# A change to a kernel

A Trainium2 kernel in Tile. Each change is traced through the code before it is run; then its result is given, and at the end why.

## The inputs

From the reference program:

~~~python
D_MODEL = 1024
BATCH = 1
SEQ = 512
DEPTH = 2
ATTN_HEADS = 16
ATTN_KV_HEADS = 4
ATTN_GROUP = ATTN_HEADS // ATTN_KV_HEADS
ATTN_HEAD_DIM = 64
ATTN_Q_DIM = ATTN_HEADS * ATTN_HEAD_DIM
ATTN_KV_DIM = ATTN_KV_HEADS * ATTN_HEAD_DIM
ATTN_IN_DIM = ATTN_Q_DIM + 2 * ATTN_KV_DIM
WINDOW = 128
ATTN_BLOCK = 128
ROPE_DIM = ATTN_HEAD_DIM // 4
ROPE_THETA = 500000.0
GDN_QK_HEADS = 8
GDN_V_HEADS = 16
GDN_HEAD_K = 128
GDN_HEAD_V = 128
GDN_CONV = 4
GDN_CHUNK = 64
GDN_KEY_DIM = GDN_QK_HEADS * GDN_HEAD_K
GDN_VAL_DIM = GDN_V_HEADS * GDN_HEAD_V
GDN_QKV_DIM = 2 * GDN_KEY_DIM + GDN_VAL_DIM
GDN_IN_DIM = GDN_QKV_DIM + GDN_VAL_DIM + 2 * GDN_V_HEADS
D_FF = 3 * D_MODEL
FFN_CONV = 3
N_ATTN_LAYERS = (DEPTH + 1) // 2
N_GDN_LAYERS = DEPTH // 2
EPS = 1e-6
kernel_name = "hybrid_swa_sink_gdn_convffn"
~~~

The reference program's inputs, by name, type and shape:

~~~text
x: float32 [1, 512, 1024]
positions: int32 [1, 512]
mixer_norm: float32 [2, 1024]
ffn_norm: float32 [2, 1024]
attn_w_in: float32 [1, 1024, 1536]
attn_q_gain: float32 [1, 64]
attn_k_gain: float32 [1, 64]
attn_sinks: float32 [1, 16]
attn_w_out: float32 [1, 1024, 1024]
gdn_w_in: float32 [1, 1024, 6176]
gdn_conv: float32 [1, 4, 4096]
gdn_a_log: float32 [1, 16]
gdn_dt_bias: float32 [1, 16]
gdn_norm: float32 [1, 128]
gdn_w_out: float32 [1, 2048, 1024]
ffn_w_up: float32 [2, 1024, 6144]
ffn_conv: float32 [2, 3, 3072]
ffn_conv_b: float32 [2, 3072]
ffn_w_down: float32 [2, 3072, 1024]
~~~

## The kernel

This version passes the check below. Parts that the changes do not touch are left out, as marked.

~~~python
import heapq
from contextlib import ExitStack
import numpy as np
import concourse.bass as bass
import concourse.tile as tile
from concourse import bacc, mybir
from concourse.bass_utils import run_bass_kernel_spmd
F32 = mybir.dt.float32
F32R = mybir.dt.float32r
I32 = mybir.dt.int32
AF = mybir.ActivationFunctionType
ALU = mybir.AluOpType
AX = mybir.AxisListType
P = 128
T = 512
NB = 4
D = 1024
KT = 8
EPS = 1e-6
def layout(x, positions, mixer_norm, ffn_norm, attn_w_in, attn_q_gain, attn_k_gain, attn_sinks,
           attn_w_out, gdn_w_in, gdn_conv, gdn_a_log, gdn_dt_bias, gdn_norm, gdn_w_out,
           ffn_w_up, ffn_conv, ffn_conv_b, ffn_w_down):
    c = np.ascontiguousarray
    a = {}
    a["xT"] = c(x[0].T.reshape(KT, P, T))
    a["up"] = c(ffn_w_up.reshape(2, KT, P, 2, 24, P).transpose(0, 4, 3, 2, 1, 5)).reshape(2, 24, 2, P, 1024)
    a["down"] = c(ffn_w_down.reshape(2, 3, 8, P, 8, P).transpose(0, 1, 4, 3, 2, 5)).reshape(2, 3, 8, P, 1024)
    cols = []
    cols.append(mixer_norm.reshape(2, KT, P).transpose(2, 0, 1).reshape(P, 16))
    cols.append(ffn_norm.reshape(2, KT, P).transpose(2, 0, 1).reshape(P, 16))
    cols.append(ffn_conv.reshape(2, 3, 24, P).transpose(3, 0, 2, 1).reshape(P, 144))
    cols.append(gdn_conv[0].reshape(4, 32, P).transpose(2, 1, 0).reshape(P, 128))
    cols.append(gdn_norm[0].reshape(P, 1))
    cols.append(ffn_conv_b.reshape(2, 24, P).transpose(2, 0, 1).reshape(P, 48))
    w = attn_w_in[0]
    w = np.concatenate([w[:, 1024:1280], w[:, :512], w[:, 1280:], w[:, 512:1024]], axis=1)
    a["win"] = c(w.reshape(2, 4, P, 6, 256).transpose(3, 0, 2, 1, 4)).reshape(6, 2, P, 1024)
    wo = attn_w_out[0].reshape(2, 2, 4, 64, D).transpose(0, 2, 1, 3, 4).reshape(KT, P, KT, P)
    a["wout"] = c(wo.reshape(2, 4, P, KT, P).transpose(0, 3, 2, 1, 4)).reshape(2, KT, P, 512)
    a["rows"] = c(np.concatenate([attn_q_gain[0], attn_k_gain[0], attn_sinks[0]]))
    a["pos"] = c(positions[0].reshape(NB, P).T)
# ... lines 42 to 44 left out
    a["cols"] = c(np.concatenate(cols, axis=1))
    w = gdn_w_in[0].reshape(KT, P, -1).transpose(1, 0, 2)
    a["gin"] = c(w[:, :, :6144].reshape(P, KT, 48, P).transpose(2, 0, 1, 3)).reshape(48, P, 1024)
    a["gba"] = c(w[:, :, 6144:]).reshape(P, KT * 32)
    a["gout"] = c(gdn_w_out[0].reshape(2, 8, P, KT, P).transpose(0, 3, 2, 1, 4)).reshape(2, KT, P, 1024)
    a["grow"] = c(np.concatenate([gdn_a_log[0], gdn_dt_bias[0]]))
    a["tri"] = c(np.triu(np.ones((P, P), np.float32)))
    a["low"] = np.where(np.arange(P)[None] < np.arange(P)[:, None], -1e30, 0.0).astype(np.float32)
    a["ident"] = np.eye(P, dtype=np.float32)
    return a
C_MIX, C_FFN, C_FCONV, C_GCONV, C_GN, C_FB, C_END = 0, 16, 32, 176, 304, 305, 353
class Builder:
    def __init__(self, tc, ctx, ins, out):
        self.tc, self.nc, self.ins, self.out = tc, tc.nc, ins, out
        pool = lambda name, bufs, **kw: ctx.enter_context(tc.tile_pool(name=name, bufs=bufs, **kw))
        self.const = pool("const", 1)
        self.wp = pool("wp", 3)
        self.big = pool("big", 36)
        self.tmp = pool("tmp", 8)
        self.small = pool("small", 3)
        self.gx = pool("gx", 1)
        self.ps = pool("ps", 8, space=bass.MemoryType.PSUM)
        self.aux = tc.nc.sync
        self.queue, self.now, self.seq = [], 0, 0
        self.dram = pool("dram", 1, space=bass.MemoryType.DRAM)
        nc = self.nc
        self.cols = self.const.tile([P, C_END], F32, name="cols")
        self.ident = self.const.tile([P, P], F32, name="ident")
        self.ones = self.const.tile([P, 1], F32, name="ones")
        nc.vector.memset(self.ones, 1.0)
    def spawn(self, gen, delay=0):
        self.seq += 1
        heapq.heappush(self.queue, (self.now + delay, self.seq, gen))
    def pump(self):
        self.now += 1
        while self.queue and self.queue[0][0] <= self.now:
            gen = heapq.heappop(self.queue)[2]
            try:
                self.spawn(gen, next(gen) or 1)
            except StopIteration:
                pass
    def until(self, done):
        while not done():
            assert self.queue
            self.pump()
    def drain(self):
        while self.queue:
            self.pump()
    def psum(self):
        return self.ps.tile([P, 512], F32, tag="ps", name="ps")
    def t2(self, dt=F32):
        return self.tmp.tile([P, T], dt, tag="t2", name="t2")
    def a2(self, dt=F32R):
        return self.big.tile([P, T], dt, tag="a2", name="a2")
    def col(self, i):
        return self.cols[:, i:i + 1]
    def weight(self, src, cols=1024, parts=1):
        nc = self.nc
        raw = self.wp.tile([P, 1024], F32, tag="raw", name="raw")
        hi = self.wp.tile([P, 1024], F32R, tag="whi", name="whi")
        lo = self.wp.tile([P, 1024], F32R, tag="wlo", name="wlo")
        w = cols // parts
        for i in range(parts):
            s = slice(i * w, (i + 1) * w)
            nc.sync.dma_start(raw[:, s], src[:, s])
            nc.scalar.copy(hi[:, s], raw[:, s])
            nc.vector.tensor_tensor(lo[:, s], raw[:, s], hi[:, s].bitcast(F32), op=ALU.subtract)
        return hi, lo
    def split(self, src, hi, lo):
        nc = self.nc
        nc.scalar.copy(hi, src)
        nc.vector.tensor_tensor(lo, src, hi.bitcast(F32), op=ALU.subtract)
    def mm3(self, ps, w, x, first, last):
        mm = self.nc.tensor.matmul
        mm(ps, w[0], x[0], start=first, stop=False)
        mm(ps, w[0], x[1], start=False, stop=False)
        mm(ps, w[1], x[0], start=False, stop=last)
    def dense(self, ps, hi, lo, x, n=KT, w=P, grain=2):
        for k in range(n):
            s = slice(k * w, (k + 1) * w)
            self.mm3(ps, (hi[:, s], lo[:, s]), x[k], k == 0, k == n - 1)
            if k % grain == grain - 1:
                self.pump()
    def rsqrt(self, y, x, n):
        nc = self.nc
        t = self.small.tile([P, 64], F32, tag="nt", name="nt")[:, :n]
        nc.vector.tensor_scalar(t.bitcast(I32), x.bitcast(I32), 1, None, op0=ALU.logical_shift_right)
        nc.vector.tensor_scalar(y.bitcast(I32), t.bitcast(I32), -1.0, float(0x5F3759DF), op0=ALU.mult, op1=ALU.add)
        nc.vector.tensor_scalar(x, x, -0.5, None, op0=ALU.mult)
        for _ in range(3):
            nc.vector.tensor_tensor(t, y, y, op=ALU.mult)
            nc.vector.tensor_tensor(t, t, x, op=ALU.mult)
            nc.vector.scalar_tensor_tensor(y, t, 1.5, y, op0=ALU.add, op1=ALU.mult)
    def norm_tile(self, h, m, gain):
        self.norm_square(h, m)
        self.norm_split(h, m, gain)
    def norm_square(self, h, m):
        nc = self.nc
        if m == 0:
            self.acc = self.t2()
            nc.scalar.activation(self.acc, h, AF.Square)
        else:
            sq = self.t2()
            nc.scalar.activation(sq, h, AF.Square)
            nc.vector.tensor_tensor(self.acc, self.acc, sq, op=ALU.add)
    def norm_split(self, h, m, gain):
        nc = self.nc
        if m == 0:
            self.u = []
        hi, lo = self.a2(), self.a2()
        g = self.col(gain + m)
        nc.scalar.activation(hi, h, AF.Copy, scale=g)
        nc.vector.scalar_tensor_tensor(lo, h, g, hi.bitcast(F32), op0=ALU.mult, op1=ALU.subtract)
        self.u.append((hi, lo))
    def norm_end(self):
        nc = self.nc
        acc, self.bc = self.acc, None
        yield 1
        ps = self.psum()
        for t in range(NB):
            nc.tensor.matmul(ps[:, t:t + 1], acc[:, t * P:(t + 1) * P], self.ones, start=True, stop=True)
        v = self.small.tile([P, NB], F32, tag="rv", name="rv")
        nc.vector.tensor_scalar(v, ps[:, :NB], 1.0 / D, EPS, op0=ALU.mult, op1=ALU.add)
        r = self.small.tile([P, NB], F32, tag="rc", name="rc")
# ... lines 169 to 174 left out
        bc = self.tmp.tile([P, T], F32, tag="rbc", name="rbc", bufs=1)
        nc.scalar.copy(bc, pb)
        self.rc, self.bc = r, bc
    def normalise(self, h, m, gain):
        nc = self.nc
        t = self.t2()
        nc.vector.tensor_tensor(t, h, self.bc, op=ALU.mult)
        hi, lo = self.a2(), self.a2()
        g = self.col(gain + m)
        nc.scalar.activation(hi, t, AF.Copy, scale=g)
        nc.vector.scalar_tensor_tensor(lo, t, g, hi.bitcast(F32), op0=ALU.mult, op1=ALU.subtract)
        self.u.append((hi, lo))
    def ffn(self, l, h, after):
        nc = self.nc
        u = self.u
        for third in range(3):
            act = []
            for j in range(third * 8, third * 8 + 8):
                gu = []
                for b in range(2):
                    hi, lo = self.weight(self.ins["up"][l, j, b])
                    ps = self.psum()
                    self.dense(ps, hi, lo, u)
                    gu.append(ps)
                cw = C_FCONV + l * 72 + j * 3
                g, y = self.t2(), self.t2()
                self.until(lambda: self.bc is not None)
                nc.vector.tensor_tensor(g, gu[0], self.bc, op=ALU.mult)
                nc.scalar.activation(y, g, AF.Identity, bias=self.col(C_FB + l * 24 + j), scale=self.col(cw + 2))
                nc.vector.scalar_tensor_tensor(y[:, 1:], g[:, :T - 1], self.col(cw + 1), y[:, 1:], op0=ALU.mult, op1=ALU.add)
                nc.vector.scalar_tensor_tensor(y[:, 2:], g[:, :T - 2], self.col(cw), y[:, 2:], op0=ALU.mult, op1=ALU.add)
                nc.scalar.activation(y, y, AF.Silu)
                t = self.t2()
                nc.vector.tensor_tensor(t, gu[1], self.bc, op=ALU.mult)
                nc.vector.tensor_tensor(t, t, y, op=ALU.mult)
                hi, lo = self.a2(), self.a2()
                self.split(t, hi, lo)
                act.append((hi, lo))
            for m in range(KT):
                hi, lo = self.weight(self.ins["down"][l, third, m])
                ps = self.psum()
                self.dense(ps, hi, lo, act)
                nc.vector.tensor_tensor(h[m], h[m], ps, op=ALU.add)
                if third == 2:
                    after(m, h[m])
    def rope(self):
        nc = self.nc
        n = NB * 8
        V = nc.vector
        new = lambda: self.ax.tile([P, n], F32, tag="ra", name="ra", bufs=10)
        pos = self.ax.tile([P, NB], I32, name="pos", bufs=1)
        nc.sync.dma_start(pos, self.ins["pos"])
        fr = self.ax.tile([P, 8], F32, name="fr", bufs=1)
        nc.sync.dma_start(fr, self.ins["freq"].partition_broadcast(P))
        pf = self.ax.tile([P, NB], F32, name="pf", bufs=1)
        V.tensor_copy(pf, pos)
# ... lines 231 to 238 left out
        def nearest(x, scale):
            o = new()
            V.tensor_scalar(o, x, scale, magic, op0=ALU.mult, op1=ALU.add)
            V.tensor_scalar(o, o, -magic, None, op0=ALU.add)
            return o
        def wrap(r, k):
            for cc in (c1, c2, c3):
                V.scalar_tensor_tensor(r, k, -cc, r, op0=ALU.mult, op1=ALU.add)
        def times(a, power):
# ... lines 248 to 259 left out
            V.scalar_tensor_tensor(r, a, float(c - hi - mid), r, op0=ALU.mult, op1=ALU.add)
            return r
        A = nearest(ang, 1.0 / 4096)
        B = new()
# ... lines 264 to 273 left out
        C = new()
# ... lines 275 to 277 left out
        self.cc = self.ax.tile([P, NB, 2, 8], F32, name="cc", bufs=1)
        self.sn = self.ax.tile([P, NB, 2, 8], F32, name="sn", bufs=1)
# ... lines 280 to 287 left out
    def attn_setup(self):
        nc = self.nc
        rows = self.ax.tile([P, 144], F32, name="rows", bufs=1)
        nc.sync.dma_start(rows, self.ins["rows"].partition_broadcast(P))
        self.rows = rows
        self.gcol = self.ax.tile([P, 2], F32, name="gcol", bufs=1)
        nc.vector.memset(self.gcol, 1.0)
        for i in range(2):
            for j in range(2):
                nc.sync.dma_start(self.gcol[j * 64 + 16:j * 64 + 64, i:i + 1], self.ins["rows"][i * 64 + 16:i * 64 + 64].unsqueeze(1))
        nc.vector.tensor_scalar(self.gcol[:, 0:1], self.gcol[:, 0:1], 0.125, None, op0=ALU.mult)
        self.band = self.ax.tile([P, 2 * P], F32, name="band", bufs=1)
        nc.sync.dma_start(self.band, self.ins["band"])
        self.rope()
    def qk_norm(self, pss, dst, gain):
        nc = self.nc
        V = nc.vector
        th = lambda t: t.rearrange("p (t h) -> p t h", h=4)
        ss = self.small.tile([P, 64], F32, tag="ss", name="ss")[:, :16]
        f = self.small.tile([P, 64], F32, tag="ss2", name="ss2")[:, :16]
        r2 = self.small.tile([P, NB], F32, tag="r2", name="r2")
# ... lines 309 to 322 left out
        for i in range(2):
            d = dst[:, i]
            w = 16 // len(pss)
            for j in range(8 // w):
                x = pss[i * (8 // w) + j][:, :w * 64]
# ... lines 328 to 330 left out
            tm = self.ax.tile([P, 2, 4, 16], F32, tag="rt", name="rt", bufs=2)
# ... lines 332 to 340 left out
    def attn(self, h, after):
        nc = self.nc
        u = self.u
        at = self.big
        stack = ExitStack()
        self.ax = stack.enter_context(self.tc.tile_pool(name="ax", bufs=2))
        kT = [at.tile([P, T], F32, tag="a2", name="a2") for _ in range(4)]
        v = self.ax.tile([P, NB, 256], F32, tag="v", name="v", bufs=1)
        qT, ao, ready = {}, {}, set()
        def post(c, pss):
            if c == 3:
                for t in range(NB):
                    nc.scalar.activation(v[:, t], pss[t // 2][:, (t % 2) * 256:(t % 2) * 256 + 256], AF.Copy, scale=self.rc[:, t:t + 1])
                ready.add("v")
                return
            qn = self.ax.tile([P, 2, 8, 64], F32, tag="qn", name="qn", bufs=2)
            self.qk_norm(pss, qn, 64 if c == 0 else 0)
            qv = qn.rearrange("p i (t h) d -> p (i t) h d", h=4)
            if c == 0:
                kd = self.ax.tile([P, NB, 4, 2, 64], F32, tag="kd", name="kd", bufs=1)
                for i in range(2):
                    (nc.scalar.copy if i else nc.vector.tensor_copy)(kd[:, :, :, i], qv)
            yield 8 if c == 0 else 11 if c > 3 else 7
            dst = kT if c == 0 else [at.tile([P, T], F32, tag="a2", name="a2") for _ in range(2)]
            for i, x in enumerate(dst):
                pt = self.psum()
                for t in range(NB):
                    a = kd[:, t, i] if c == 0 else qv[:, t, 2 * i:2 * i + 2]
                    nc.tensor.transpose(pt[:, t * P:(t + 1) * P], a.rearrange("p h d -> p (h d)"), self.ident)
                nc.scalar.activation(x, pt, AF.Copy, scale=self.gcol[:, (c == 0):(c == 0) + 1])
                yield 1
            if c:
                g = c - 1 if c < 3 else c - 2
                qT[g] = dst
                ready.add(g)
        def lane():
            pairs = [(i, n) for i in range(2) for n in range(NB)]
            sc, pT = {}, {}
            for x in range(len(pairs) + 2):
                if x >= 2:
                    while "v" not in ready:
                        yield 1
                    i, n = pairs[x - 2]
                    if n == 0:
                        ao[i] = [(self.a2(), self.a2()) for _ in range(4)]
                    po = self.psum()
                    both = [pT.pop((x - 2, j)) for j in range(2)]
                    for b in range(len(both[0])):
                        for j in range(2):
                            self.attn_values(n, 2 * i + j, both[j], v, po, b)
                    for g in range(4):
                        s = slice(n * P, (n + 1) * P)
                        hi, lo = ao[i][g]
                        self.split(po[:, g * P:(g + 1) * P], hi[:, s], lo[:, s])
                    if n == NB - 1:
                        ready.add(("o", i))
                    yield 1
                for j in range(2):
                    if x < len(pairs):
                        i, n = pairs[x]
                        kv = 2 * i + j
                        while 2 * i not in ready or 2 * i + 1 not in ready:
                            yield 1
                        sc[x, j] = self.attn_scores(n, kv, qT[kv], kT[kv])
                        yield 2
                    if 1 <= x < len(pairs) + 1:
                        pT[x - 1, j] = self.attn_turn(pairs[x - 1][1], sc.pop((x - 1, j)))
                        yield 1
        for c in range(6):
            W = self.W0 if c == 0 else [self.weight(self.ins["win"][c, kp]) for kp in range(2)]
            pss = [self.psum() for _ in range(2 if c else NB)]
            order = [(t, k) for t in range(NB) for k in range(KT)] if c else [(t, k) for k in range(KT) for t in range(NB)]
            for i, (t, k) in enumerate(order):
                ts = slice(t * P, (t + 1) * P)
                ps = pss[t // 2][:, (t % 2) * 256:(t % 2) * 256 + 256] if c else pss[t][:, :256]
                hi, lo = W[k // 4]
                s = slice(k % 4 * 256, k % 4 * 256 + 256)
                self.mm3(ps, (u[k][0][:, ts], u[k][1][:, ts]), (hi[:, s], lo[:, s]), k == 0, k == KT - 1)
                if i % 4 == 3:
                    self.pump()
            self.until(lambda: self.bc is not None)
            self.spawn(post(c, pss))
            if c == 0:
                self.attn_setup()
            if c == 2:
                self.spawn(lane())
        for i in range(2):
            self.until(lambda: ("o", i) in ready)
            for m in range(KT):
                hi, lo = self.weight(self.ins["wout"][i, m], 512)
                ps = self.psum()
                self.dense(ps, hi, lo, ao[i], 4)
                if i == 0:
                    self.pump()
                nc.vector.tensor_tensor(h[m], h[m], ps, op=ALU.add)
                if i:
                    after(m, h[m])
        stack.close()
    def attn_scores(self, n, kv, qT, kT):
        nc = self.nc
        W = P if n == 0 else 2 * P
        k0 = 0 if n == 0 else (n - 1) * P
        sc = self.ax.tile([P, 4, 2 * P], F32, tag="sc", name="sc", bufs=4)
        mx = self.small.tile([P, 4], F32, tag="mx", name="mx")
        nm = self.small.tile([P, 4], F32, tag="nm", name="nm")
        sm = self.small.tile([P, 4], F32, tag="sm", name="sm")
        es = self.small.tile([P, 4], F32, tag="es", name="es")
# ... lines 448 to 453 left out
        for g in range(4):
            nc.vector.tensor_tensor_reduce(sc[:, g, :W], pss[g % 2][:, (g // 2) * W:(g // 2) * W + W],
                                           self.band[:, 2 * P - W:], 1.0, sink[:, g:g + 1], ALU.add, ALU.max, mx[:, g:g + 1])
        nc.vector.tensor_scalar(nm, mx, -1.0, None, op0=ALU.mult)
        nc.vector.tensor_tensor(es, sink, mx, op=ALU.subtract)
        nc.scalar.activation(es, es, AF.Exp)
        for g in range(4):
            nc.scalar.activation(sc[:, g, :W], sc[:, g, :W], AF.Exp, bias=nm[:, g:g + 1], accum_out=sm[:, g:g + 1])
        nc.vector.tensor_tensor(sm, sm, es, op=ALU.add)
        nc.vector.reciprocal(sm, sm)
        for g in range(4):
            if g % 2:
                nc.scalar.activation(sc[:, g, :W], sc[:, g, :W], AF.Copy, scale=sm[:, g:g + 1])
            else:
                nc.vector.tensor_scalar(sc[:, g, :W], sc[:, g, :W], sm[:, g:g + 1], None, op0=ALU.mult)
        return sc
    def attn_turn(self, n, sc):
        nc = self.nc
        out = []
        for b in range(1 if n == 0 else 2):
            pt = self.psum()
            for g in range(4):
                nc.tensor.transpose(pt[:, g * P:(g + 1) * P], sc[:, g, b * P:(b + 1) * P], self.ident)
            pT = self.ax.tile([P, T], F32, tag="pT", name="pT", bufs=6)
            nc.scalar.copy(pT, pt)
            out.append(pT)
        return out
    def attn_values(self, n, kv, pT, v, po, b):
        j, last = kv % 2, len(pT) - 1
        blk = n - last + b
        self.nc.tensor.matmul(po[j * 64:j * 64 + 64, :], v[:, blk, kv * 64:kv * 64 + 64], pT[b], start=b == 0, stop=b == last,
                              skip_group_check=True)
    def in_tile(self, j, u):
        hi, lo = self.weight(self.ins["gin"][j])
        ps = self.psum()
        self.dense(ps, hi, lo, u)
        return ps
    def conv(self, j, ps, dst, raw=False):
        nc = self.nc
        g = ps
        if raw:
            g = self.t2()
            nc.vector.tensor_tensor(g, ps, self.bc, op=ALU.mult)
        cw = C_GCONV + j * 4
        nc.scalar.activation(dst, g, AF.Copy, scale=self.col(cw + 3))
        for i in range(1, 4):
            nc.vector.scalar_tensor_tensor(dst[:, i:], g[:, :T - i], self.col(cw + 3 - i), dst[:, i:], op0=ALU.mult, op1=ALU.add)
        nc.scalar.activation(dst, dst, AF.Silu)
    def turn(self, src):
        pt = self.psum()
        for n in range(NB):
            s = slice(n * P, (n + 1) * P)
            self.nc.tensor.transpose(pt[:, s], src[:, s], self.ident)
        return pt
    def hub(self, name, h=16):
        return self.gx.tile([P, NB, h], F32, name=name, bufs=1)
    def gates(self, u, ready):
        nc, gx = self.nc, self.gx
        V = nc.vector
        flat = lambda t: t.rearrange("p n h -> p (n h)")
        tri = gx.tile([P, P], F32, name="tri")
        self.low = gx.tile([P, P], F32, name="low")
        full = gx.tile([P, P], F32, name="full")
        grow = gx.tile([P, 32], F32, name="grow")
        self.aux.dma_start(tri, self.ins["tri"])
        self.aux.dma_start(self.low, self.ins["low"])
        self.aux.dma_start(grow, self.ins["grow"].partition_broadcast(P))
        V.memset(full, 1.0)
        hi, lo = self.weight(self.ins["gba"], 256)
        ps = self.psum()
        for k in range(KT):
            s = slice(k * 32, (k + 1) * 32)
            self.mm3(ps[:32], (hi[:, s], lo[:, s]), u[k], k == 0, k == KT - 1)
        ba = self.t2()
        V.tensor_tensor(ba[:32], ps[:32], self.bc[:32], op=ALU.mult)
        yield 2
        pt = self.psum()
        for t in range(NB):
# ... lines 532 to 540 left out
        ea = gx.tile([P, 16], F32, name="ea")
# ... lines 542 to 558 left out
        ps = self.psum()
        nc.tensor.matmul(ps[:, 0:64], tri, flat(x), start=True, stop=True)
        nc.tensor.matmul(ps[:, 64:128], full, flat(x), start=True, stop=True)
        both = gx.tile([P, 2, NB, 16], F32, name="both")
# ... lines 563 to 573 left out
        bt = gx.tile([P, P], F32, name="bt")
        V.tensor_copy(bt, pt[:, 0:P])
        self.rowd = self.dram.tile([2, NB, 16, P], F32, name="rowd")
        self.aux.dma_start(self.rowd.rearrange("i n h c -> (i n h) c"), bt)
        ready.add("gates")
    def inv_norm(self, ss, name):
        r = self.hub(name, 8)
        self.nc.vector.tensor_scalar(ss, ss, EPS, None, op0=ALU.add)
        self.rsqrt(r.rearrange("p n h -> p (n h)"), ss.rearrange("p n h -> p (n h)"), 32)
        return r
    def gdn(self, h, hd, stack, after):
        nc, gx = self.nc, self.gx
        V = nc.vector
        dram = lambda nm, sh: self.dram.tile(sh, F32, name=nm)
        four = lambda t: t.rearrange("p (n c) -> p n c", n=NB)
        ready = set()
        u, self.u = self.u, []
        d = self.d = {nm: dram(nm + "d", [8, P, 2, NB, P]) for nm in ("v", "z", "D")}
        d["kt"] = dram("ktd", [8, P, T])
        d["kk"], d["T"], d["N"] = dram("kkd", [P, 16, NB, P]), dram("Td", [P, 16, NB, 32]), dram("Nd", [P, 16, NB, 32])
# ... lines 594 to 596 left out
        self.ssk = ss["k"]
        def post_qk(nm, j, ps):
            x = self.a2(F32)
            (kT if nm == "k" else qT).append(x)
            self.conv(j + (8 if nm == "k" else 0), ps, x, nm == "k")
            yield 7 if nm == "k" else 10
            pt = self.turn(x)
            if nm == "k":
                t = self.t2()
                nc.scalar.copy(t, pt)
                self.aux.dma_start(d["kt"][j], t)
            junk = self.t2()
            for n in range(NB):
                s = slice(n * P, (n + 1) * P)
                nc.scalar.activation(junk[:, s], pt[:, s], AF.Square, accum_out=ss[nm][:, n, j:j + 1])
            ready.add((nm, j))
            if j == 7 and nm == "q":
                self.rq = self.inv_norm(ss["q"], "rq")
                V.tensor_scalar(self.rq, self.rq, float(P ** -0.5), None, op0=ALU.mult)
                ready.add("rq")
        def post_v(hh, ps):
            x = self.t2()
            self.conv(16 + hh, ps, x)
            yield 7
            pt = self.turn(x)
            vb = self.t2()
            for n in range(NB):
                s = slice(n * P, (n + 1) * P)
                nc.scalar.activation(vb[:, s], pt[:, s], AF.Copy, scale=self.beta[:, n, hh:hh + 1])
            self.aux.dma_start(d["v"][hh // 2, :, hh % 2], four(vb))
            ready.add(("v", hh))
        self.spawn(self.gates(u, ready), 33)
        for j in range(8):
            ps = self.in_tile(8 + j, u)
            self.until(lambda: self.bc is not None)
            self.spawn(post_qk("k", j, ps))
            self.normalise(h[j], j, C_MIX + 8)
# ... lines 634 to 636 left out
        sp = st.enter_context(self.tc.tile_pool(name="sp", bufs=1, reuse_waits="tile"))
        sy = ExitStack()
        xp = sy.enter_context(self.tc.tile_pool(name="xp", bufs=1, side="right", reuse_waits="tile"))
        self.spawn(self.decays(sp, ready))
        self.spawn(self.solve(xp, ready))
        outs = {}
        def enter():
            if "systems" in ready and "rx" not in ready:
                ready.add("rx")
                st.close()
                rx = st.enter_context(self.tc.tile_pool(name="rx", bufs=2, reuse_waits="tile"))
                self.spawn(self.recur(rx, ready, outs))
        count = {"z": 0, "q": 0}
        for nm in "zzqzzqzzqzzqzzzzzzzzqqqq":
            j = count[nm]
            count[nm] += 1
            if nm == "q":
                self.spawn(post_qk("q", j, self.in_tile(j, un)))
            else:
                ps = self.in_tile(32 + j, un)
                z = self.t2()
                nc.scalar.copy(z, ps)
                self.aux.dma_start(d["z"][j // 2, :, j % 2], four(z))
            enter()
        for hh in range(16):
# ... lines 662 to 665 left out
        hp = self.load_h(stack)
        for half in range(2):
            have = lambda n: lambda: all(("o", hh) in ready for hh in range(8 * half, 8 * half + n))
            early = 2
            self.until(have(6))
            part = []
            for m in range(KT):
                if half == 0:
                    nc.sync.dma_start(hp[m], hd[m])
                hi, lo = self.weight(self.ins["gout"][half, m])
                ps = self.psum()
                for k in range(6):
                    s = slice(k * P, (k + 1) * P)
                    self.mm3(ps, (hi[:, s], lo[:, s]), outs[8 * half + k], k == 0, False)
                    if k % 2:
                        self.pump()
                part.append((m, ps, hi, lo))
                if m < early - 1:
                    continue
                self.until(have(8))
                for m, ps, hi, lo in part:
                    for k in (6, 7):
                        s = slice(k * P, (k + 1) * P)
                        self.mm3(ps, (hi[:, s], lo[:, s]), outs[8 * half + k], False, k == 7)
                    self.pump()
                    V.tensor_tensor(hp[m], hp[m], ps, op=ALU.add)
                    if half == 1:
                        after(m, hp[m])
                part = []
        st.close()
        return hp
    def decays(self, sp, ready):
        nc = self.nc
        V = nc.vector
        d, gc = self.d, None
        while "gates" not in ready or ("k", 7) not in ready:
            yield 1
        gc = self.gc
# ... lines 704 to 714 left out
        bt = self.gx.tile([64, P], F32, name="bt2")
        V.tensor_copy(bt, pt[:64, 0:P])
        for m in range(2):
            self.aux.dma_start(d["bk"][m].rearrange("h n c -> n h c"), bt[:, m * 64:m * 64 + 64])
        def rows(hk):
            D = sp.tile([P, 2, NB, P], F32, tag="D", name="D", bufs=2)
            for j in range(2):
                self.aux.dma_start(D[:, j], self.rowd[0, :, 2 * hk + j].partition_broadcast(P))
            return D
        D = rows(0)
        for hk in range(8):
# ... lines 726 to 733 left out
            nc.scalar.activation(D, D, AF.Exp)
            self.aux.dma_start(d["D"][hk], D)
            nxt = rows(hk + 1) if hk < 7 else None
            yield 3
            kd = sp.tile([P, 2, NB, P], F32, tag="kd", name="kd", bufs=2)
            for n in range(NB):
                V.scalar_tensor_tensor(kd[:, :, n], kk[:, n * P:(n + 1) * P].unsqueeze(1).broadcast_to([P, 2, P]), rk[:, n, hk:hk + 1],
                                       D[:, :, n], op0=ALU.mult, op1=ALU.mult)
            self.aux.dma_start(d["kk"][:, 2 * hk:2 * hk + 2], kd)
            D = nxt
            yield 3
        ready.add("systems")
    def solve(self, sp, ready):
        nc = self.nc
        V = nc.vector
        d = self.d
        while "systems" not in ready:
            yield 1
        X = sp.tile([P, 2, 32, 32], F32, name="X")
        bk = sp.tile([P, 2, 32], F32, name="bk")
        for m in range(2):
            ms = slice(m * 64, m * 64 + 64)
            self.aux.dma_start(bk[ms], d["bk"][m].rearrange("h n (i c) -> (h n) i c", i=2))
            for i in range(2):
                q = slice(m * 64 + i * 32, m * 64 + i * 32 + 32)
                self.aux.dma_start(X[ms, i], d["kk"][q, :, :, q].rearrange("s h n c -> (h n) s c"))
        for i in range(2):
            V.tensor_tensor(X[:, i], X[:, i], bk[:, i:i + 1].broadcast_to([P, 32, 32]), op=ALU.mult)
        yield 1
        for j in range(1, 31):
            w = 31 - j
            tm = sp.tile([P, 480], F32, name="tm")[:, :2 * j * w].rearrange("p (i s c) -> p i s c", i=2, c=w)
# ... lines 766 to 770 left out
        for m in range(2):
            for i in range(2):
                q = slice(m * 64 + i * 32, m * 64 + i * 32 + 32)
                self.aux.dma_start(d["T"][q].rearrange("s h n c -> (h n) s c"), X[m * 64:m * 64 + 64, i])
        for i in range(2):
            for b in range(2):
# ... lines 777 to 783 left out
    def recur(self, rx, ready, outs):
        nxt = self.prologue(rx, 0, ready)
        w = yield from nxt
        for hk in range(8):
            cur = w
            chain = self.chain(rx, hk, cur, ready)
            pro = self.prologue(rx, hk + 1, ready) if hk < 7 else None
            w = None
            live = True
            while live or (pro is not None and w is None):
                if live:
                    try:
                        next(chain)
                    except StopIteration:
                        live = False
                        self.spawn(self.epilogue(rx, hk, cur, ready, outs))
                if pro is not None and w is None:
                    try:
                        next(pro)
                    except StopIteration as e:
                        w = e.value
                yield 1
    def prologue(self, rx, hk, ready):
        nc = self.nc
        V = nc.vector
        d = self.d
        hs = slice(2 * hk, 2 * hk + 2)
        big = lambda nm, n=NB, bufs=2: rx.tile([P, 2, n, P], F32, tag=nm, name=nm, bufs=bufs)
        TT, D, vb, kd, kk = big("TT"), big("D"), big("vb"), big("kd", 3, 1), big("kk", NB, 1)
        qd = rx.tile([P, 3, 2, P], F32, tag="qd", name="qd", bufs=2)
        NT = rx.tile([P, 2, NB, 64], F32, tag="NT", name="NT", bufs=1)
        kt = rx.tile([P, NB, P], F32, tag="kt", name="kt", bufs=1)
# ... lines 816 to 835 left out
        x1 = rx.tile([P, 2, NB, 32], F32, tag="x1", name="x1", bufs=1)
# ... lines 837 to 869 left out
        x2 = rx.tile([P, 2, NB, 64], F32, tag="x2", name="x2", bufs=1)
# ... lines 871 to 881 left out
        while ("v", 2 * hk) not in ready or ("v", 2 * hk + 1) not in ready:
            yield 1
        self.aux.dma_start(vb, d["v"][hk])
        yield 2
        return TT, D, vb, kd, qd
    def chain(self, rx, hk, tiles, ready):
        nc = self.nc
        V = nc.vector
        TT, qk, vb, kd, qd = tiles
        S = rx.tile([P, 2, P], F32, tag="S", name="S", bufs=2)
        o = [self.psum() for _ in range(2)]
        self.o = o
        self.mo = self.small.tile([P, 2, NB], F32, tag="mo", name="mo")
        self.ob = [self.t2() for _ in range(2)]
        for n in range(NB):
            s = slice(n * P, (n + 1) * P)
# ... lines 898 to 909 left out
            vn = rx.tile([P, 2, P], F32, tag="vn", name="vn", bufs=2)
# ... lines 911 to 919 left out
            if n < NB - 1:
                if n == 0:
                    nc.scalar.copy(S, pu[:, :2 * P].rearrange("p (j c) -> p j c", j=2))
                else:
                    for j in range(2):
                        h = 2 * hk + j
# ... lines 926 to 928 left out
    def epilogue(self, rx, hk, tiles, ready, outs):
        nc = self.nc
        V = nc.vector
        o = self.o
        z = rx.tile([P, 2, T], F32, tag="z", name="z", bufs=1)
        self.aux.dma_start(z, self.d["z"][hk].rearrange("p j n c -> p j (n c)"))
        mo, ob = self.mo, self.ob
        fq = self.rq[:, :, hk].unsqueeze(1).broadcast_to([P, 2, NB])
        rs = self.small.tile([P, 2, NB], F32, tag="rs", name="rs")
# ... lines 938 to 949 left out
        for j in range(2):
            pt = self.turn(ob[j])
            V.scalar_tensor_tensor(z[:, j], pt, self.col(C_GN), z[:, j], op0=ALU.mult, op1=ALU.mult)
            hi, lo = self.a2(), self.a2()
            self.split(z[:, j], hi, lo)
            outs[2 * hk + j] = (hi, lo)
            ready.add(("o", 2 * hk + j))
            yield 1
    def load_h(self, stack):
        pool = stack.enter_context(self.tc.tile_pool(name="hp", bufs=1, side="right", reuse_waits="tile"))
        return [pool.tile([P, T], F32, name=f"h{m}") for m in range(KT)]
    def run(self, stages):
        nc = self.nc
        gains = {"attn": C_MIX, "ffn0": C_FFN, "gdn": C_MIX + 8, "ffn1": C_FFN + 8}
        stack = ExitStack()
        h = self.load_h(stack)
        self.first = stages[0] == "attn"
        for m in range(KT):
            nc.sync.dma_start(h[m], self.ins["xT"][m])
            if m == 0:
                nc.sync.dma_start(self.cols, self.ins["cols"])
            if self.first and m in (0, 1):
                self.W0 = (self.W0 if m else []) + [self.weight(self.ins["win"][0, m], 1024, 2)]
            if self.first:
                self.norm_split(h[m], m, gains[stages[0]])
            else:
                self.norm_tile(h[m], m, gains[stages[0]])
        nc.sync.dma_start(self.ident, self.ins["ident"])
        if self.first:
            for m in range(KT):
                self.norm_square(h[m], m)
        self.spawn(self.norm_end(), 1)
        for i, s in enumerate(stages):
            if i + 1 < len(stages):
                after = lambda m, hm: self.norm_tile(hm, m, gains[stages[i + 1]])
            else:
                after = lambda m, hm: nc.sync.dma_start(self.out[m], hm)
            if s == "gdn":
                hd = self.dram.tile([KT, P, T], F32, name="hd")
                for m in range(KT):
                    nc.sync.dma_start(hd[m], h[m])
                h = self.gdn(h, hd, stack, after)
            elif s == "attn":
                self.attn(h, after)
            else:
                self.ffn(int(s[3]), h, after)
            if i + 1 < len(stages):
                self.spawn(self.norm_end(), 1)
        stack.close()
def build(tc, ins, out, stages=("attn", "ffn0", "gdn", "ffn1")):
    with ExitStack() as ctx:
        Builder(tc, ctx, ins, out).run(stages)
def kernel(**inputs):
    arrays = layout(**{k: np.asarray(v) for k, v in inputs.items()})
    nc = bacc.Bacc("TRN2", target_bir_lowering=False, num_devices=1)
    ins = {k: nc.dram_tensor(f"in_{k}", v.shape, mybir.dt.from_np(v.dtype), kind="ExternalInput").ap()
           for k, v in arrays.items()}
    out = nc.dram_tensor("out_h", (KT, P, T), F32, kind="ExternalOutput").ap()
    with tile.TileContext(nc) as tc:
        build(tc, ins, out)
    r = run_bass_kernel_spmd(nc, [{f"in_{k}": v for k, v in arrays.items()}], core_ids=[0])
    return np.ascontiguousarray(r.results[0]["out_h"].reshape(D, T).T)[None]
~~~

## The check

Each version is built for the chip and then run in the instruction-level simulator with its race detector on. The run must end, and the outputs must be finite and agree with the reference within bounds. A version can fail by a data race, a semaphore race, a deadlock, NaN or inf, wrong values, a read of memory that it has not written, or a refusal by the build. The simulator fills memory that was never written with NaN and refuses most reads of bytes that still belong to an earlier tile. Tile gives a tile its slot at its first write; tiles of one tag take their slots in the order in which the code first writes them, while other ready work may be reordered; a deadlock over slots is found when the kernel is built.

## Change 1, to the kernel above

~~~diff
--- before.py
+++ after.py
@@ -52,6 +52,7 @@
     a["low"] = np.where(np.arange(P)[None] < np.arange(P)[:, None], -1e30, 0.0).astype(np.float32)
     a["ident"] = np.eye(P, dtype=np.float32)
     return a
+ZQ = "zzqzzqzzqzzqzzzzzzzzqqqq"
 C_MIX, C_FFN, C_FCONV, C_GCONV, C_GN, C_FB, C_END = 0, 16, 32, 176, 304, 305, 353
 class Builder:
     def __init__(self, tc, ctx, ins, out):
@@ -110,6 +111,36 @@
             nc.scalar.copy(hi[:, s], raw[:, s])
             nc.vector.tensor_tensor(lo[:, s], raw[:, s], hi[:, s].bitcast(F32), op=ALU.subtract)
         return hi, lo
+    def plan(self, stages):
+        ins, seq = self.ins, []
+        for s in stages:
+            if s == "attn":
+                seq += [(ins["win"][c, kp], 1024, 1 if c else 2) for c in range(6) for kp in range(2)]
+                seq += [(ins["wout"][i, m], 512, 1) for i in range(2) for m in range(KT)]
+            elif s == "gdn":
+                seq += [(ins["gin"][j], 1024, 1) for j in list(range(8, 16)) + self.gdn_order() + list(range(16, 32))]
+                seq += [(ins["gout"][half, m], 1024, 1) for half in range(2) for m in range(KT)]
+            else:
+                for third in range(3):
+                    seq += [(ins["up"][int(s[3]), j, b], 1024, 1) for j in range(third * 8, third * 8 + 8) for b in range(2)]
+                    seq += [(ins["down"][int(s[3]), third, m], 1024, 1) for m in range(KT)]
+        self.seq_w, self.done_w, self.held, self.split_w = seq, 0, 0, []
+    def gdn_order(self):
+        at = {"z": 32, "q": 0}
+        out = []
+        for nm in ZQ:
+            out.append(at[nm])
+            at[nm] += 1
+        return out
+    def fetch(self):
+        if self.done_w < len(self.seq_w) and self.held + len(self.split_w) < 3:
+            self.split_w.append(self.weight(*self.seq_w[self.done_w]))
+            self.done_w += 1
+    def take(self):
+        if not self.split_w:
+            self.fetch()
+        self.held += 1
+        return self.split_w.pop(0)
     def split(self, src, hi, lo):
         nc = self.nc
         nc.scalar.copy(hi, src)
@@ -119,12 +150,16 @@
         mm(ps, w[0], x[0], start=first, stop=False)
         mm(ps, w[0], x[1], start=False, stop=False)
         mm(ps, w[1], x[0], start=False, stop=last)
-    def dense(self, ps, hi, lo, x, n=KT, w=P, grain=2):
+    def dense(self, ps, x, n=KT, w=P, grain=2):
+        hi, lo = self.take()
         for k in range(n):
+            if k == n // 2:
+                self.fetch()
             s = slice(k * w, (k + 1) * w)
             self.mm3(ps, (hi[:, s], lo[:, s]), x[k], k == 0, k == n - 1)
             if k % grain == grain - 1:
                 self.pump()
+        self.held -= 1
     def rsqrt(self, y, x, n):
         nc = self.nc
         t = self.small.tile([P, 64], F32, tag="nt", name="nt")[:, :n]
@@ -192,9 +227,8 @@
             for j in range(third * 8, third * 8 + 8):
                 gu = []
                 for b in range(2):
-                    hi, lo = self.weight(self.ins["up"][l, j, b])
                     ps = self.psum()
-                    self.dense(ps, hi, lo, u)
+                    self.dense(ps, u)
                     gu.append(ps)
                 cw = C_FCONV + l * 72 + j * 3
                 g, y = self.t2(), self.t2()
@@ -211,9 +245,8 @@
                 self.split(t, hi, lo)
                 act.append((hi, lo))
             for m in range(KT):
-                hi, lo = self.weight(self.ins["down"][l, third, m])
                 ps = self.psum()
-                self.dense(ps, hi, lo, act)
+                self.dense(ps, act)
                 nc.vector.tensor_tensor(h[m], h[m], ps, op=ALU.add)
                 if third == 2:
                     after(m, h[m])
@@ -407,7 +440,8 @@
                         pT[x - 1, j] = self.attn_turn(pairs[x - 1][1], sc.pop((x - 1, j)))
                         yield 1
         for c in range(6):
-            W = self.W0 if c == 0 else [self.weight(self.ins["win"][c, kp]) for kp in range(2)]
+            W = [self.take() for _ in range(2)]
+            self.fetch()
             pss = [self.psum() for _ in range(2 if c else NB)]
             order = [(t, k) for t in range(NB) for k in range(KT)] if c else [(t, k) for k in range(KT) for t in range(NB)]
             for i, (t, k) in enumerate(order):
@@ -418,6 +452,7 @@
                 self.mm3(ps, (u[k][0][:, ts], u[k][1][:, ts]), (hi[:, s], lo[:, s]), k == 0, k == KT - 1)
                 if i % 4 == 3:
                     self.pump()
+            self.held -= 2
             self.until(lambda: self.bc is not None)
             self.spawn(post(c, pss))
             if c == 0:
@@ -427,9 +462,8 @@
         for i in range(2):
             self.until(lambda: ("o", i) in ready)
             for m in range(KT):
-                hi, lo = self.weight(self.ins["wout"][i, m], 512)
                 ps = self.psum()
-                self.dense(ps, hi, lo, ao[i], 4)
+                self.dense(ps, ao[i], 4)
                 if i == 0:
                     self.pump()
                 nc.vector.tensor_tensor(h[m], h[m], ps, op=ALU.add)
@@ -484,9 +518,8 @@
         self.nc.tensor.matmul(po[j * 64:j * 64 + 64, :], v[:, blk, kv * 64:kv * 64 + 64], pT[b], start=b == 0, stop=b == last,
                               skip_group_check=True)
     def in_tile(self, j, u):
-        hi, lo = self.weight(self.ins["gin"][j])
         ps = self.psum()
-        self.dense(ps, hi, lo, u)
+        self.dense(ps, u)
         return ps
     def conv(self, j, ps, dst, raw=False):
         nc = self.nc
@@ -519,7 +552,9 @@
         self.aux.dma_start(self.low, self.ins["low"])
         self.aux.dma_start(grow, self.ins["grow"].partition_broadcast(P))
         V.memset(full, 1.0)
-        hi, lo = self.weight(self.ins["gba"], 256)
+        raw, hi, lo = self.t2(), self.a2(), self.a2()
+        self.aux.dma_start(raw[:, :256], self.ins["gba"])
+        self.split(raw[:, :256], hi[:, :256], lo[:, :256])
         ps = self.psum()
         for k in range(KT):
             s = slice(k * 32, (k + 1) * 32)
@@ -647,7 +682,7 @@
                 rx = st.enter_context(self.tc.tile_pool(name="rx", bufs=2, reuse_waits="tile"))
                 self.spawn(self.recur(rx, ready, outs))
         count = {"z": 0, "q": 0}
-        for nm in "zzqzzqzzqzzqzzzzzzzzqqqq":
+        for nm in ZQ:
             j = count[nm]
             count[nm] += 1
             if nm == "q":
@@ -672,13 +707,15 @@
             for m in range(KT):
                 if half == 0:
                     nc.sync.dma_start(hp[m], hd[m])
-                hi, lo = self.weight(self.ins["gout"][half, m])
+                hi, lo = self.take()
                 ps = self.psum()
                 for k in range(6):
                     s = slice(k * P, (k + 1) * P)
                     self.mm3(ps, (hi[:, s], lo[:, s]), outs[8 * half + k], k == 0, False)
                     if k % 2:
                         self.pump()
+                    if k == 3:
+                        self.fetch()
                 part.append((m, ps, hi, lo))
                 if m < early - 1:
                     continue
@@ -687,6 +724,7 @@
                     for k in (6, 7):
                         s = slice(k * P, (k + 1) * P)
                         self.mm3(ps, (hi[:, s], lo[:, s]), outs[8 * half + k], False, k == 7)
+                    self.held -= 1
                     self.pump()
                     V.tensor_tensor(hp[m], hp[m], ps, op=ALU.add)
                     if half == 1:
@@ -964,12 +1002,13 @@
         stack = ExitStack()
         h = self.load_h(stack)
         self.first = stages[0] == "attn"
+        self.plan(stages)
         for m in range(KT):
             nc.sync.dma_start(h[m], self.ins["xT"][m])
             if m == 0:
                 nc.sync.dma_start(self.cols, self.ins["cols"])
             if self.first and m in (0, 1):
-                self.W0 = (self.W0 if m else []) + [self.weight(self.ins["win"][0, m], 1024, 2)]
+                self.fetch()
             if self.first:
                 self.norm_split(h[m], m, gains[stages[0]])
             else:
~~~

### Trace

1. The hunks in order.
 - `ZQ`: the z/q order string becomes a module constant.
 - `plan`, `gdn_order`, `fetch`, `take`: a list of weight sources, counters `done_w` and `held`, list `split_w`. Tags `raw`, `whi`, `wlo` (pool `wp`, 3 slots each) are used through `weight`.
 - `dense`: takes its own weight, fetches the next at `k == n // 2`, lowers `held` at the end.
 - `ffn` (two hunks): `up` and `down` weights come from `dense`.
 - `attn` (three hunks): two `take` and one `fetch` per `c`, `held -= 2`; `wout` through `dense`.
 - `in_tile`: the weight comes from `dense`.
 - `gates`: the `gba` weight leaves pool `wp`; raw goes to tag `t2` (8 slots), hi and lo to tag `a2` (36 slots).
 - `gdn`: loop over `ZQ`; `gout` uses `take`, `fetch` at `k == 3`, `held -= 1`.
 - `run`: `self.plan(stages)`, and `fetch` replaces `W0`.

2. Does the plan match consumption? Attention: `win` c 0..5 with kp 0..1 (12 entries), then `wout` 16 with 512 columns, the order of the loops. FFN: per third, 16 `up` then 8 `down`, as in `ffn`. GDN: 8..15 for `in_tile(8 + j, u)`; `gdn_order` gives 32, 33, 0, 34, 35, 1, ... with 16 z and 8 q, as `32 + j` and `j`; then 16..31 for the `hh` loop, whose lines 662 to 665 are left out. Then `gout`. On the printed lines each tile meets its own weight.

3. Can `take` pop an empty list? In `run`, two fetches leave `split_w` at 2. At c=0 two takes make `held` 2 and the list 0; `fetch` sees 2+0<3 and makes the list 1; the end returns `held` to 0. At c=1 the first take pops; the second finds the list empty, fetches with `held` 1, and pops; then one more fetch. c=5 ends with `wout[0,0]` prefetched. Each `dense` then has `held` 1, list 0 at the middle, fetches one, and ends with `held` 0, list 1. In `gout`, m=0 has `held` 1 and the list 1; m=1 has `held` 2, list 0, and fetches to 3; the closing loop runs for both and `held` is 0. The last tile finds `done_w` at the end. The list is never empty at a pop, and no more than three weights are live in code, so the `wp` rotation closes.

4. Operands in `gates`. `raw[:, :256]` receives `ins["gba"]` of `[P, 256]`; `split` writes hi by a ScalarE copy and lo by VectorE, both in SBUF. The matmuls read columns 0..255 only, so nothing unwritten is read. The operands are legal, and no SBUF is added. What remains is when tag `a2` has slots.

5. Question: who owns the 36 `a2` slots when `gates` asks for two? Entering `gdn`, `u` is 8 pairs, 16 tiles, written by `norm_tile` in the FFN's last third. `normalise(h[j], ...)` adds two per j (16 in all), and `post_qk("k", ...)` adds one `x = self.a2(F32)` per j, kept by `kT.append(x)`.

6. Pump counts. `dense` with n=8, grain 2 pumps four times. Let the clock be 0 at `self.spawn(self.gates(u, ready), 33)`. `in_tile` j ends at pump 4(j+1); `post_qk` is spawned with delay 0 and first runs at pump 4(j+1)+1, in the next tile. So `x0` is requested at pump 5, after the first `normalise`; `x6` at pump 29; `x7` at pump 33. `until(bc)` adds pumps only if `norm_end` takes more than four; it starts at pump 1 and yields 1, but lines 169 to 174 are left out. Any further yield there would have to be sizeable to move `gates` ahead of `x6`.

7. Running the tag. After `normalise` of j: 16 + 2(j+1) + j tiles. j=0: 18. j=3: 27. j=6: 16+14+6 = 36, exactly full. Then `x6` is number 37 (pump 29), the pair of `normalise(h[7])` is 38 and 39, and `x7` is 40 (pump 33). At pump 33 the heap holds `post_qk` with time 32 and `gates` with time 33, so `x7` is requested first. `gates` then asks for hi and lo: numbers 41 and 42.

8. Which slot can `x6` take? The `un` tiles stay live: the z, q and v projections read them later. The `kT` tiles are gathered in a list; lines 726 to 733, which produce `kk` in `decays`, are left out, and their last read is not printed. The list has no other evident purpose, and `decays` forms `kk` only after `("k", 7)`. The `u` tiles remain. The last reader of every `u[k]` is `self.mm3(ps[:32], (hi[:, s], lo[:, s]), u[k], ...)` in `gates`, for k = 0..7. So no `u` slot is released until those matmuls run.

9. In the old code, the gate matmuls read hi and lo from `wp`, which needs no `a2` slot. They follow only the first two k steps of the first z projection, which read `un0` and `un1`, so they can run, free `u[0]` onward, and let 37 to 40 be placed. That resolves how 40 requests fit into 36 slots there.

10. In the new code, the gate matmuls need numbers 41 and 42 written. Tiles of one tag receive slots in code order of first write, so 41 waits for 37 to 40. Number 37 (`x6`, first written by `nc.scalar.activation(dst, g, AF.Copy, ...)` in `conv`) waits for a `u` release. The `u` release waits for the gate matmuls. The cycle is: `x6` → release of `u` → gate matmuls → hi, lo → `x6`. Reordering other ready work does not help, since the order within a tag is fixed.

11. Could other `a2` tiles release in time? The FFN's `act` pairs and its own `u` have last readers before `gdn`, so they are already excluded from the 36. If early `kT` tiles did die after `turn(x)`, five or six slots would be free by then; this is the only printed gap. Against it, the delay of 33 and the list both fit long-lived `kT`.

12. Remaining places: the raw `t2` of `gates` waits only for earlier `t2` readers and has the same first-write order; its own release by `split` is caught in the cycle. Semaphores are generated by Tile, so no wait is hand-removed. PSUM use is unchanged.

13. Weighing: the weight plan and counters hold. The two `a2` tiles in `gates` are requested after the tag is oversubscribed by four, and the only tiles that could make room are read by the matmuls they feed. The forecast is a slot deadlock, found when the kernel is built. The doubt is the unseen last read of `kT` and the unseen yields of `norm_end`.

Verdict before the run: it deadlocks (chance of passing: 9 in 100).

### Result

The version deadlocked.

~~~text
DeadlockException: Deadlock detected!
Tile a2_5543 (needed by I-5546, InstActivation from kernel.py::531) is waiting for a slot of tag 'a2' (without tag= or offset=, a tile's tag is its name) of pool 'big' (bufs=36); all of that tag's slots are held by a2_4840, a2_4841, a2_4879, a2_4880, a2_4918, a2_4919, a2_4957, a2_4958, a2_4996, a2_4997, a2_5035, a2_5036, a2_5074, a2_5075, a2_5113, a2_5114, a2_5197, a2_5198, a2_5208, a2_5242, a2_5243, a2_5253, a2_5300, a2_5301, a2_5311, a2_5358, a2_5359, a2_5369, a2_5416, a2_5417, a2_5427, a2_5474, a2_5475, a2_5485, a2_5532, a2_5533.
Tile whi_5831 (needed by I-5834, InstTensorCopy from kernel.py::111) is waiting for a slot of tag 'whi' (without tag= or offset=, a tile's tag is its name) of pool 'wp' (bufs=3); all of that tag's slots are held by whi_5558, whi_5664, whi_5745.
Tile raw_5992 (needed by I-5995, InstDMACopy from kernel.py::110) is waiting for a slot of tag 'raw' (without tag= or offset=, a tile's tag is its name) of pool 'wp' (bufs=3); all of that tag's slots are held by raw_5830, raw_5894, raw_5952.
If the tiles on a line above must be live at the same time, raise bufs= for their tag or give some of them another tag.
  line 1047, in kernel: with tile.TileContext(nc) as tc:
~~~

## Trying a fix

Step 10 found it: a2_5543 is `x6`; the 36 holders are 16 `u`, 14 `un` and six `kT` tiles. The `whi` and `raw` lines follow from it. Here the gate pair leaves `a2`; `t2` keeps it out of `wp` too.

~~~diff
--- before.py
+++ after.py
@@ -553,5 +553,5 @@
         self.aux.dma_start(grow, self.ins["grow"].partition_broadcast(P))
         V.memset(full, 1.0)
-        raw, hi, lo = self.t2(), self.a2(), self.a2()
+        raw, hi, lo = self.t2(), self.t2(F32R), self.t2(F32R)
         self.aux.dma_start(raw[:, :256], self.ins["gba"])
         self.split(raw[:, :256], hi[:, :256], lo[:, :256])
~~~

The gate matmuls no longer wait for `a2`, so they can read `u` and free its slots for `x6`. The new risk is tag `t2`, 8 slots: the conv tiles `g` of `x6` and `x7` and `t` of the last `normalise` may be stuck meanwhile. With `raw`, `hi`, `lo` and `ba` that makes 7, and the other earlier users can drain. SBUF does not grow. The left-out lines and a hidden second fault remain as doubts. Chance of passing: 87 in 100.

The patched version passed the check.

The pass confirms that freeing the gate pair from `a2` opens the build's cycle, and the check finds no second fault in the whole program, left-out lines included; the patched version was not run on a chip. The patch cures the fault and keeps the weight plan, with `gba` still out of `wp`. It gives up two more `t2` slots while the gates run. The forecast's count of 7 rests on reading the code; the run does not measure it.

## Why change 1 failed

The check's rule decides it: first writes within a tag keep code order, so a tile cannot pass an earlier request of its tag, even when its reader is what would free that request's slot. In the first kernel `self.weight(self.ins["gba"], 256)` took `wp` slots that came free without any waiting `a2` tile, so the gate matmuls could run and `u` could drain.

On a chip. The build stops while the instructions are being ordered, so no program exists and nothing reaches a chip.

The trace in hindsight. Steps 7 to 10 decided it, and the run bears them out. Step 11's doubt about `kT` is settled: six earlier `x` tiles still hold slots. Step 6's doubt about the unseen yields of `norm_end` is settled in effect, since `x6` waits with the gate tiles not among the holders. Step 8 rested on left-out lines for the last read of `kT`, and step 2 left lines 662 to 665 open. Step 12's note on `raw` names no separate fault; the patched version keeps `raw` in `t2`.

To carry over. When a change moves an operand into a shared tag, count that tag's live tiles and pending first writes at that point, and check that the instruction needing the new tile is not the last reader that must free a slot for an earlier request or for the new tile itself.
